# Router logits of the second gate sweep: two column-tiled half sums with the weights stationary, followed by a joining matmul

A Trainium2 kernel in raw Bass, reviewed for correctness before it was run.

## The reference

~~~python
import functools
import jax, jax.numpy as jnp
from jax import lax
import numpy as np
D_MODEL = 1024
BATCH = 1
SEQ = 2048
DEPTH = 1
DEC_BATCH = 8
DEC_SEQ = 4
PAST_LEN = 2048
PAGE_SIZE = 128
CHUNK = 128
A_GROUPS = 4
A_WIDTH = D_MODEL // 2
A_GROUP_DIM = A_WIDTH // A_GROUPS
HEAD_DIM = 64
B_HEADS = (D_MODEL // 2) // HEAD_DIM
B_KV_HEADS = 2
B_GROUP = B_HEADS // B_KV_HEADS
WINDOW = 128
ROPE_THETA = 10000.0
N_BRANCH = 2
N_GROUPS = 4
EXPERTS_PER_GROUP = 8
N_EXPERTS = N_GROUPS * EXPERTS_PER_GROUP
TOP_K = 2
EXPERT_HIDDEN = D_MODEL // 4
MOE_BLOCK = 128
EPS = 1e-6
Q_WIDTH = B_HEADS * HEAD_DIM
KV_WIDTH = B_KV_HEADS * HEAD_DIM
PROJ_SPLITS = [A_WIDTH, 2 * A_WIDTH, 2 * A_WIDTH + Q_WIDTH, 2 * A_WIDTH + Q_WIDTH + KV_WIDTH, 2 * A_WIDTH + Q_WIDTH + 2 * KV_WIDTH]
PROJ_COLS = 2 * A_WIDTH + Q_WIDTH + 2 * KV_WIDTH + N_BRANCH * D_MODEL
kernel_name = "gated_parallel_chunkmlp_swa_hmoe_step"
def rms_norm(x, g):
    x32 = x.astype(jnp.float32)
    y = x32 * lax.rsqrt(jnp.mean(x32 * x32, axis=-1, keepdims=True) + EPS)
    return (y * g.astype(jnp.float32)).astype(x.dtype)
def layer_norm(x, g, b):
    x32 = x.astype(jnp.float32)
    mu = jnp.mean(x32, axis=-1, keepdims=True)
    xc = x32 - mu
    y = xc * lax.rsqrt(jnp.mean(xc * xc, axis=-1, keepdims=True) + EPS)
    return (y * g.astype(jnp.float32) + b.astype(jnp.float32)).astype(x.dtype)
def adaln_params(c, w_ada, b_ada):
    m = jax.nn.silu(c) @ w_ada + b_ada
    return [p[:, None, :] for p in jnp.split(m, 6, axis=-1)]
def rope(x, positions):
    half = HEAD_DIM // 2
    inv = jnp.power(jnp.float32(ROPE_THETA), -2.0 * jnp.arange(half, dtype=jnp.float32) / HEAD_DIM)
    ang = positions.astype(jnp.float32)[:, None] * inv[None, :]
    cos = jnp.cos(ang)[:, None, :]
    sin = jnp.sin(ang)[:, None, :]
    x32 = x.astype(jnp.float32)
    x1, x2 = x32[..., :half], x32[..., half:]
    return jnp.concatenate([x1 * cos - x2 * sin, x2 * cos + x1 * sin], axis=-1).astype(x.dtype)
def sink_softmax(s, sink):
    m = jnp.maximum(jnp.max(s, axis=-1, keepdims=True), sink)
    e = jnp.exp(s - m)
    z = jnp.sum(e, axis=-1, keepdims=True) + jnp.exp(sink - m)
    return e / z
def chunk_spatial_gate(u, v_n, w_s, b_s):
    n, l, wd = v_n.shape
    nc = -(-l // CHUNK)
    lp = nc * CHUNK
    vp = jnp.pad(v_n, ((0, 0), (0, lp - l), (0, 0))).reshape(n, nc, CHUNK, A_GROUPS, A_GROUP_DIM)
    w = w_s * jnp.tril(jnp.ones((CHUNK, CHUNK), w_s.dtype))
    mixed = jnp.einsum('gij,ncjgd->ncigd', w, vp) + b_s.T[None, None, :, :, None]
    return u * mixed.reshape(n, lp, wd)[:, :l]
def swa_prompt(q, k, v, sinks):
    n, s_len, _, dh = q.shape
    nb = s_len // WINDOW
    qb = q.reshape(n, nb, WINDOW, B_KV_HEADS, B_GROUP, dh)
    kb = k.reshape(n, nb, WINDOW, B_KV_HEADS, dh)
    vb = v.reshape(n, nb, WINDOW, B_KV_HEADS, dh)
    prev = lambda t: jnp.concatenate([jnp.zeros_like(t[:, :1]), t[:, :-1]], axis=1)
    kk = jnp.concatenate([prev(kb), kb], axis=2)
    vv = jnp.concatenate([prev(vb), vb], axis=2)
    s = jnp.einsum('bnqhgd,bnkhd->bnhgqk', qb, kk).astype(jnp.float32) * (HEAD_DIM ** -0.5)
    qi = jnp.arange(WINDOW)[:, None]
    kj = jnp.arange(2 * WINDOW)[None, :]
    band = (kj >= qi) & (kj <= qi + WINDOW)
    not_first = jnp.arange(nb)[:, None, None] > 0
    valid = band[None] & (not_first | (kj >= WINDOW)[None])
    s = jnp.where(valid[None, :, None, None], s, -jnp.inf)
    sink = sinks.reshape(B_KV_HEADS, B_GROUP).astype(jnp.float32)[None, None, :, :, None, None]
    p = sink_softmax(s, sink)
    o = jnp.einsum('bnhgqk,bnkhd->bnqhgd', p.astype(vv.dtype), vv).reshape(n, s_len, B_HEADS * dh)
    cw = min(WINDOW, s_len)
    return o, k[:, s_len - cw:], v[:, s_len - cw:]
def swa_sample(q, k, v, cache_k, cache_v, sinks):
    n, t_len, _, dh = q.shape
    cw = cache_k.shape[1]
    kk = jnp.concatenate([cache_k.astype(k.dtype), k], axis=1)
    vv = jnp.concatenate([cache_v.astype(v.dtype), v], axis=1)
    qg = q.reshape(n, t_len, B_KV_HEADS, B_GROUP, dh)
    s = jnp.einsum('bqhgd,bkhd->bhgqk', qg, kk).astype(jnp.float32) * (HEAD_DIM ** -0.5)
    q_pos = PAST_LEN + jnp.arange(t_len)
    k_pos = jnp.concatenate([PAST_LEN - cw + jnp.arange(cw), PAST_LEN + jnp.arange(t_len)])
    diff = q_pos[:, None] - k_pos[None, :]
    valid = (diff >= 0) & (diff <= WINDOW)
    s = jnp.where(valid[None, None, None], s, -jnp.inf)
    sink = sinks.reshape(B_KV_HEADS, B_GROUP).astype(jnp.float32)[None, :, :, None, None]
    p = sink_softmax(s, sink)
    o = jnp.einsum('bhgqk,bkhd->bqhgd', p.astype(vv.dtype), vv).reshape(n, t_len, B_HEADS * dh)
    return o, k, v
def hier_route(h, w_rg, b_rg, w_re, b_re):
    lg = (h @ w_rg).astype(jnp.float32) + b_rg.astype(jnp.float32)
    pg = jax.nn.softmax(lg, axis=-1)
    g_sel = jnp.argmax(lg, axis=-1)
    p_top = jnp.take_along_axis(pg, g_sel[:, None], axis=-1)
    le = ((h @ w_re).astype(jnp.float32) + b_re.astype(jnp.float32)).reshape(-1, N_GROUPS, EXPERTS_PER_GROUP)
    le_g = jnp.take_along_axis(le, g_sel[:, None, None], axis=1)[:, 0]
    top_v, top_i = lax.top_k(le_g, TOP_K)
    wts = p_top * jax.nn.softmax(top_v, axis=-1)
    idx = (g_sel[:, None] * EXPERTS_PER_GROUP + top_i).astype(jnp.int32)
    return idx, wts
def routed_experts(h, idx, wts, w_gate, w_up, w_down):
    n, d = h.shape
    a = n * TOP_K
    flat_e = idx.reshape(-1)
    order = jnp.argsort(flat_e).astype(jnp.int32)
    sorted_e = flat_e[order]
    counts = jnp.zeros((N_EXPERTS,), jnp.int32).at[flat_e].add(1)
    padded = (counts + MOE_BLOCK - 1) // MOE_BLOCK * MOE_BLOCK
    pad_end = jnp.cumsum(padded)
    pad_start = pad_end - padded
    seg_start = jnp.cumsum(counts) - counts
    rank = jnp.arange(a, dtype=jnp.int32) - seg_start[sorted_e]
    dest = pad_start[sorted_e] + rank
    n_blocks = -(-a // MOE_BLOCK) + N_EXPERTS
    rows = n_blocks * MOE_BLOCK
    tok_sorted = order // TOP_K
    row_token = jnp.full((rows,), n, jnp.int32).at[dest].set(tok_sorted)
    block_expert = jnp.minimum(jnp.searchsorted(pad_end, jnp.arange(n_blocks, dtype=jnp.int32) * MOE_BLOCK, side='right'), N_EXPERTS - 1)
    h_pad = jnp.concatenate([h, jnp.zeros((1, d), h.dtype)], axis=0)
    xb = h_pad[row_token].reshape(n_blocks, MOE_BLOCK, d)
    def one_group(args):
        xg, e = args
        return (jax.nn.silu(xg @ w_gate[e]) * (xg @ w_up[e])) @ w_down[e]
    yb = lax.map(one_group, (xb, block_expert)).reshape(rows, d)
    y_sorted = yb[dest] * wts.reshape(-1)[order][:, None].astype(h.dtype)
    return jax.ops.segment_sum(y_sorted, tok_sorted, num_segments=n)
def layer_forward(x, c, positions, attn_fn, w_ada, b_ada, norm1_g, w_in, ln_v_g, ln_v_b, w_s, b_s, w_pa, w_pb, w_o, norm2_g, w_rg, b_rg, w_re, b_re, w_gate, w_up, w_down):
    n, l, d = x.shape
    shift1, scale1, gate1, shift2, scale2, gate2 = adaln_params(c, w_ada, b_ada)
    h = rms_norm(x, norm1_g) * (1 + scale1) + shift1
    u, v_a, q, k, v_b, gates = jnp.split(h @ w_in, PROJ_SPLITS, axis=-1)
    u = jax.nn.gelu(u)
    v_n = layer_norm(jax.nn.gelu(v_a), ln_v_g, ln_v_b)
    out_a = chunk_spatial_gate(u, v_n, w_s, b_s)
    q = rope(q.reshape(n, l, B_HEADS, HEAD_DIM), positions)
    k = rope(k.reshape(n, l, B_KV_HEADS, HEAD_DIM), positions)
    v_b = v_b.reshape(n, l, B_KV_HEADS, HEAD_DIM)
    out_b, k_rows, v_rows = attn_fn(q, k, v_b)
    g = jax.nn.sigmoid(gates.astype(jnp.float32)).astype(x.dtype)
    g_a, g_b = jnp.split(g, N_BRANCH, axis=-1)
    merged = g_a * (out_a @ w_pa) + g_b * (out_b @ w_pb)
    x = x + gate1 * (merged @ w_o)
    h2 = (rms_norm(x, norm2_g) * (1 + scale2) + shift2).reshape(n * l, d)
    idx, wts = hier_route(h2, w_rg, b_rg, w_re, b_re)
    y = routed_experts(h2, idx, wts, w_gate, w_up, w_down).reshape(n, l, d)
    x = x + gate2 * y
    return x, k_rows, v_rows, v_n
def setup_inputs(seed: int = 0) -> dict:
    key = jax.random.key(seed)
    ks = jax.random.split(key, 32)
    f32 = jnp.float32
    def nrm(k, shape, scale=1.0):
        return jax.random.normal(k, shape, f32) * scale
    L = DEPTH
    D = D_MODEL
    cw = min(WINDOW, PAST_LEN)
    return {
        'x_prompt': nrm(ks[0], (BATCH, SEQ, D)),
        'x_sample': nrm(ks[1], (DEC_BATCH, DEC_SEQ, D)),
        'cache_k': nrm(ks[2], (L, DEC_BATCH, cw, B_KV_HEADS, HEAD_DIM)),
        'cache_v': nrm(ks[3], (L, DEC_BATCH, cw, B_KV_HEADS, HEAD_DIM)),
        'c_prompt': nrm(ks[4], (BATCH, D)),
        'c_sample': nrm(ks[5], (DEC_BATCH, D)),
        'w_ada': nrm(ks[6], (L, D, 6 * D), 0.5 * D ** -0.5),
        'b_ada': nrm(ks[7], (L, 6 * D), 0.02),
        'norm1_g': 1.0 + nrm(ks[8], (L, D), 0.02),
        'w_in': nrm(ks[9], (L, D, PROJ_COLS), D ** -0.5),
        'ln_v_g': 1.0 + nrm(ks[10], (L, A_WIDTH), 0.02),
        'ln_v_b': nrm(ks[11], (L, A_WIDTH), 0.02),
        'w_s': nrm(ks[12], (L, A_GROUPS, CHUNK, CHUNK), CHUNK ** -0.5),
        'b_s': 1.0 + nrm(ks[13], (L, A_GROUPS, CHUNK), 0.02),
        'attn_sinks': nrm(ks[14], (L, B_HEADS), 0.5),
        'w_pa': nrm(ks[15], (L, A_WIDTH, D), A_WIDTH ** -0.5),
        'w_pb': nrm(ks[16], (L, Q_WIDTH, D), Q_WIDTH ** -0.5),
        'w_o': nrm(ks[17], (L, D, D), D ** -0.5),
        'norm2_g': 1.0 + nrm(ks[18], (L, D), 0.02),
        'w_rg': nrm(ks[19], (L, D, N_GROUPS), D ** -0.5),
        'b_rg': nrm(ks[20], (L, N_GROUPS), 0.01),
        'w_re': nrm(ks[21], (L, D, N_EXPERTS), D ** -0.5),
        'b_re': nrm(ks[22], (L, N_EXPERTS), 0.01),
        'w_gate': nrm(ks[23], (L, N_EXPERTS, D, EXPERT_HIDDEN), D ** -0.5),
        'w_up': nrm(ks[24], (L, N_EXPERTS, D, EXPERT_HIDDEN), D ** -0.5),
        'w_down': nrm(ks[25], (L, N_EXPERTS, EXPERT_HIDDEN, D), EXPERT_HIDDEN ** -0.5),
        'normf_g': 1.0 + nrm(ks[26], (D,), 0.02),
    }
def reference(x_prompt, x_sample, cache_k, cache_v, c_prompt, c_sample, w_ada, b_ada, norm1_g, w_in, ln_v_g, ln_v_b, w_s, b_s, attn_sinks, w_pa, w_pb, w_o, norm2_g, w_rg, b_rg, w_re, b_re, w_gate, w_up, w_down, normf_g):
    xp, xs = x_prompt, x_sample
    pos_p = jnp.arange(xp.shape[1])
    pos_s = PAST_LEN + jnp.arange(xs.shape[1])
    kp_list, vp_list, ks_list, vs_list, cv_list = [], [], [], [], []
    for l in range(DEPTH):
        lw = (w_ada[l], b_ada[l], norm1_g[l], w_in[l], ln_v_g[l], ln_v_b[l], w_s[l], b_s[l], w_pa[l], w_pb[l], w_o[l], norm2_g[l], w_rg[l], b_rg[l], w_re[l], b_re[l], w_gate[l], w_up[l], w_down[l])
        prompt_attn = functools.partial(swa_prompt, sinks=attn_sinks[l])
        sample_attn = functools.partial(swa_sample, cache_k=cache_k[l], cache_v=cache_v[l], sinks=attn_sinks[l])
        xp, kp, vp, _ = layer_forward(xp, c_prompt, pos_p, prompt_attn, *lw)
        xs, k_s, v_s, cv_s = layer_forward(xs, c_sample, pos_s, sample_attn, *lw)
        kp_list.append(kp)
        vp_list.append(vp)
        ks_list.append(k_s)
        vs_list.append(v_s)
        cv_list.append(cv_s)
    y_prompt = rms_norm(xp, normf_g)
    y_sample = rms_norm(xs, normf_g)
    k_prompt = jnp.stack(kp_list)
    v_prompt = jnp.stack(vp_list)
    k_sample = jnp.stack(ks_list)
    v_sample = jnp.stack(vs_list)
    chunk_v_sample = jnp.stack(cv_list)
    return (y_prompt, y_sample, k_prompt, v_prompt, k_sample, v_sample, chunk_v_sample)
_drawn_inputs = setup_inputs
def setup_inputs(seed=0):
    import zlib
    import numpy as np
    out = dict(_drawn_inputs(seed))
    spreads = {}
    factors = {'cache_k': 2.884,
     'norm1_g': 2.69,
     'ln_v_g': 2.686,
     'ln_v_b': 2.755,
     'b_s': 8.0,
     'attn_sinks': 63.882,
     'norm2_g': 5.338,
     'b_rg': 8.0,
     'b_re': 8.0,
     'normf_g': 7.669}
    for name, (base, spread) in spreads.items():
        noise = np.random.default_rng([zlib.crc32(name.encode()), seed]).standard_normal(out[name].shape)
        drawn = base * np.exp(spread * noise) if base else spread * noise
        out[name] = __import__('jax').numpy.asarray(drawn.astype(out[name].dtype))
    for name, factor in factors.items():
        out[name] = (out[name] * factor).astype(out[name].dtype)
    return out
~~~

## The kernel before

This version passed the check below.

Parts that the change does not touch are left out, as marked.

~~~python
from contextlib import ExitStack
import numpy as np
import concourse.bass as bass
from concourse import mybir
F32 = mybir.dt.float32
F32R = mybir.dt.float32r
I32 = mybir.dt.int32
U32 = mybir.dt.uint32
ALU = mybir.AluOpType
ACT = mybir.ActivationFunctionType
AX_X = mybir.AxisListType.X
P = 128
D = 1024
KD = D // P
SEQ = 2048
PAST = 2048
DEC_B, DEC_T = 8, 4
MS = DEC_B * DEC_T
NT = SEQ // P
TOKENS = SEQ + MS
AW = 512
GROUPS_A = 4
HD = 64
NH = 8
NKV = 2
NC = NH // NKV
WIN = 128
N_GROUPS, PER_GROUP = 4, 8
NE = N_GROUPS * PER_GROUP
EH = 256
HALF = HD // 2
EPS = 1e-6
MIX_COLS = 2 * AW + NH * HD + 2 * NKV * HD
GATE_A, GATE_B = MIX_COLS, MIX_COLS + D
MASKED = -1.0e30
REGION = (TOKENS + P - 1) // P * P
MAX_BLOCKS = (2 * TOKENS + NE * P) // P
TABLE = (NE + 1) * REGION + P
ROUTE_STEPS = 18
RING = 4
# ... lines 41 to 50 left out
def constants():
    inv = np.power(10000.0, -2.0 * np.arange(HALF) / HD).astype(np.float32)
    pos = np.concatenate([np.arange(SEQ), np.tile(PAST + np.arange(DEC_T), DEC_B)]).astype(np.float32)
# ... lines 54 to 75 left out
def program(nc, a, outs):
    stack = ExitStack()
    with stack:
        def dram(name, shape, dt=F32):
            return nc.dram_tensor(name, shape, dt).ap()
# ... lines 81 to 91 left out
        kept = {
            "counts": stack.enter_context(nc.sbuf_tensor("expert_counts", [P, NE], F32)),
            "ident": stack.enter_context(nc.sbuf_tensor("identity", [P, P], F32)),
            "c_t": stack.enter_context(nc.sbuf_tensor("silu_c_T", [P, KD, 1 + DEC_B], F32)),
# ... lines 96 to 106 left out
def tools(nc, ctx):
    def sb(name, shape, dt=F32):
        return ctx.enter_context(nc.sbuf_tensor(name, shape, dt))
# ... lines 110 to 114 left out
    def sem(name):
        used.append(nc.alloc_semaphore(name))
# ... lines 117 to 121 left out
def banks(nc, ctx, name):
    return [ctx.enter_context(nc.psum_tensor(f"{name}{n}", [P, 512], F32)) for n in range(8)]
# ... lines 124 to 128 left out
def sweep_mixers(nc, a, s, kept, outs):
    k_prompt, v_prompt, k_sample, v_sample, chunk_v = outs[2:]
    with ExitStack() as ctx:
# ... lines 132 to 135 left out
        with nc.sbuf_tensor("w_mix_raw", [P, KD, MIX_COLS], F32) as w_raw:
            pass
        w_lo = sb("w_mix_lo", [P, KD, MIX_COLS], F32R)
        with nc.sbuf_tensor("w_ada_slices", [P, KD - 1, 2 * D], F32) as w_ada:
# ... lines 140 to 206 left out
        S = NT
        R = 1 + DEC_B
# ... lines 209 to 219 left out
        HQ = NKV * NC * DEC_T
# ... lines 221 to 227 left out
        def _(sp):
            sp.dma_start(c_rows[0:1, :], a["c_prompt"]).then_inc(c_in, 16)
            sp.dma_start(c_rows[1:R, :], a["c_sample"]).then_inc(c_in, 16)
            sp.dma_start(kept["ident"][:, :], a["ident"]).then_inc(ident_in, 16)
            for k in range(KD):
                sp.dma_start(slices[k], a["w_ada"][0, k * P:(k + 1) * P, 0:2 * D]).then_inc(ada_in[k], 16)
            sp.dma_start(x[:, :], a["x_prompt"][0, 0:P, :]).then_inc(x_in, 16)
            sp.wait_ge(zeroed, 4)
            for j in range(4):
                rows = slice(32 * j, 32 * j + R)
                sp.dma_start(ada[rows, :], a["b_ada"][0:1, j * 512:(j + 1) * 512].to_broadcast([R, 512])).then_inc(bias_in, 16)
                if j >= 2:
                    sp.dma_start(gains[rows, :], a["norm1_g"][0:1, (j - 2) * 512:(j - 1) * 512].to_broadcast([R, 512])).then_inc(bias_in, 16)
            for k in range(KD):
                sp.dma_start(w_raw[:, k, :], a["w_in"][0, k * P:(k + 1) * P, 0:MIX_COLS]).then_inc(raw_in[k], 16)
# ... lines 243 to 389 left out
        def _(act):
# ... lines 391 to 402 left out
            def keep_k(i):
                act.wait_ge(scored, i + 1)
                nc.scalar.copy(kT[:, 0, :], kT[:, 1, :]).then_inc(k_moved, 1)
            def keep_v(i, first):
                if not first:
                    act.wait_ge(pv_done, i)
                nc.scalar.copy(vv[:, 0, :], vv[:, 1, :]).then_inc(v_moved, 1)
                act.wait_ge(v_moved, i * 2 + 1)
                nc.scalar.copy(vv[:, 1, :], vv[:, 2, :]).then_inc(v_moved, 1)
            def back_probs(i):
                act.wait_ge(p_turned, i + 1)
# ... lines 414 to 416 left out
            def back_out(i):
                act.wait_ge(pv_done, i + 1)
                if not isinstance(i, int) or i > 0:
                    act.wait_ge(stored_ob, i * 16)
                nc.scalar.copy(obT[:, 0, :], ps[4][:, :]).then_inc(obT_hi, 1)
            def values(i, m, first):
                act.wait_ge(kv_done, i + 1)
                if not first:
                    act.wait_ge(v_moved, i * 2)
                nc.scalar.copy(vv[0:m, 2, :], ps[1 if first else 2][0:m, 128:256]).then_inc(vb_ready, 1)
            def gelu_v(i, m):
                act.wait_ge(v_done, i + 1)
                nc.scalar.activation(v[0:m, :], ps[3][0:m, :], ACT.Gelu_apprx_tanh).then_inc(v_gelu, 1)
            def turned(i, m, first):
                act.wait_ge(qk_turned, i + 1)
                nc.scalar.copy(qT[:, :, 0:m], ps[0][:, :].rearrange("p (k m) -> p k m", m=P)[:, :, 0:m]).then_inc(qT_ready, 1)
                if not first:
                    act.wait_ge(k_moved, i)
                nc.scalar.copy(kT[:, 1, 0:m], ps[1][:, 0:m]).then_inc(kT_ready, 1)
            def gelu_u(i, m, first):
                act.wait_ge(u_done, i + 1)
# ... lines 438 to 440 left out
            def out_a(i, first):
                act.wait_ge(oa_turned, i + 1)
                if not first:
                    act.wait_ge(stored_oa, i * 16)
                nc.scalar.copy(oaT[:, 0, :], ps[2][:, :]).then_inc(oaT_hi, 1)
            def softmax(i):
                for h in range(NH):
# ... lines 448 to 451 left out
            def tile(i, first=False, m_next=P):
# ... lines 453 to 457 left out
                if first:
                    act.wait_ge(ws_turned, 1)
                    nc.scalar.copy(wsT[:, :, :], ps[6][:, :].rearrange("p (g i) -> p g i", i=P)).then_inc(wsT_ready, 1)
                    nc.scalar.copy(wsT_s[:, :, :], ps[7][0:MS, 0:4 * MS].rearrange("p (g i) -> p g i", i=MS)).then_inc(wsT_ready, 1)
                else:
                    back_out(i - 1)
# ... lines 464 to 469 left out
            def high_w(k):
                act.wait_ge(raw_in[k], 16)
                nc.scalar.copy(w_hi[:, k, :], w_raw[:, k, :]).then_inc(w_hi_ready, 1)
            act.wait_ge(c_in, 32)
            nc.scalar.activation(c_tanh, c_rows, ACT.Tanh, scale=0.5).then_inc(c_tanhed, 1)
# ... lines 475 to 479 left out
            for k in range(2, KD):
                high_w(k)
                if k >= KD - 4:
                    n = k - (KD - 4)
                    part, j = ((0, 2), (0, 3), (1, 0), (1, 1))[n]
                    act.wait_ge(d_norm if n < 2 else h_ready, 1)
                    nc.scalar.copy(mod[:, part, (j % 2) * 512:(j % 2 + 1) * 512], ps[4 + j][:, :]).then_inc(mod_ready, 1)
            square(1, P)
            tile(0, True)
# ... lines 489 to 719 left out
        def _(pe):
# ... lines 721 to 836 left out
            for j in (2, 3, 0, 1):
                rows = slice(32 * j, 32 * j + 32)
                nc.tensor.matmul(ps[4 + j][:, :], chosen[rows, j, :], ada[rows, :], start=True, stop=True,
                                 tile_position=(32 * j, 0)).then_inc(spread, 1)
            turn_h(0, P, True)
            tile(0, P, True)
# ... lines 843 to 859 left out
            for b in range(DEC_B):
                rows = slice(b % 4 * HQ, (b % 4 + 1) * HQ)
                nc.tensor.matmul(ps[4 + b // 4][rows, 0:P], q_apart[:, b, :], ckT[:, b, :], start=True, stop=True,
                                 tile_position=(0, b % 4 * HQ))
                last = nc.tensor.matmul(ps[4 + b // 4][rows, P:P + DEC_T], q_apart[:, b, :], kT[:, 1, b * DEC_T:(b + 1) * DEC_T],
                                        start=True, stop=True, tile_position=(0, b % 4 * HQ))
            last.then_inc(smp_scored, 1)
            pe.wait_ge(smp_dve, 13)
# ... lines 868 to 882 left out
def gate_a(nc, a, s, kept, sem, ps, weights, shared):
    with ExitStack() as ctx:
        sb = lambda name, shape, dt=F32: ctx.enter_context(nc.sbuf_tensor(name, shape, dt))
        w, raw, raw_in, raw_hi, raw_lo, raw_used, sample_T, quarter = weights
        Q = D // 4
        KW = KD + 8
# ... lines 889 to 892 left out
        R = 1 + DEC_B
        PARTS = (GATE1, SHIFT2, SCALE2, GATE2)
# ... lines 895 to 911 left out
        def on_sync(sp):
# ... lines 913 to 919 left out
            def load(i, par):
                if not isinstance(i, int) or i > 2:
                    sp.wait_ge(pb_done, i - 1)
                load_h(i - 1, par)
# ... lines 924 to 968 left out
        def on_scalar(act):
            def high(ks):
                for k in ks:
                    act.wait_ge(raw_in[k], landed(k))
                    nc.scalar.copy(w(0, k), raw(k)).then_inc(raw_hi, 1)
            high(range(KD + 4))
            act.wait_ge(raw_used, KD)
            nc.scalar.activation(tg[:, 0:Q], ps[4][:, 0:Q], ACT.Tanh, scale=0.5).then_inc(tanhed, 1)
            high(range(KD + 4, KW))
            act.wait_ge(raw_used, KW)
            nc.scalar.copy(pb[:, 0, 0:Q], ps[6][:, 0:Q]).then_inc(pb_ready, 1)
            def tile(i, par, second):
                act.wait_ge(gated, i + 1)
# ... lines 982 to 984 left out
                last.then_inc(tanhed, 1)
                if isinstance(i, int) and i == NT:
                    shared["split_gate"](act)
                act.wait_ge(pb_done, i + 1)
                if second is not None:
                    act.wait_ge(stored_pb[par], second)
                for n in range(2):
                    last = nc.scalar.copy(pb[:, par, n * 512:(n + 1) * 512], ps[4 + n][:, :])
                last.then_inc(pb_ready, 1)
            tile(1, 1, None)
# ... lines 995 to 998 left out
        def on_vector(dve):
# ... lines 1000 to 1032 left out
            for half in range(2):
                dve.wait_ge(ada_done, NT - 1 + half)
                at = slice(half * 512, (half + 1) * 512)
                for j in range(4):
                    rows = slice(32 * j, 32 * j + R)
                    nc.vector.tensor_tensor(sums[rows, at], ps[6 + half][rows, :], sums[rows, at], ALU.add).then_inc(ada_rows, 1)
            dve.wait_ge(ada_rows, 8)
            rows = slice(32 * PARTS.index(SCALE2), 32 * PARTS.index(SCALE2) + R)
            nc.vector.scalar_tensor_tensor(out=sums[rows, :], in0=sums[rows, :], scalar=1.0, in1=gain[rows, :],
                                           op0=ALU.add, op1=ALU.mult).then_inc(ada_scaled, 1)
            tile(NT, 0, 16 * NT // 2)
        def on_tensor(pe):
# ... lines 1045 to 1067 left out
            def sample(k):
                pe.wait_ge(raw_in[k], landed(k))
                bank, first, last = (4, 0, KD - 1) if k < KD else (7, KD, KD + 3) if k < KD + 4 else (6, KD + 4, KW - 1)
                for j in range(4):
                    done = nc.tensor.matmul(ps[bank][j * MS:(j + 1) * MS, 0:Q], sample_T[:, k, :], raw(k)[:, j * Q:(j + 1) * Q],
                                            start=(k == first), stop=(k == last), tile_position=(0, j * MS))
                    if j == 2 and k == last:
                        done.then_inc((gated, pa_done, pb_done)[(KD - 1, KD + 3, KW - 1).index(k)], 1)
                done.then_inc(raw_used, 1)
# ... lines 1077 to 1096 left out
            def condition(i, half, landed, first=False, last=False):
                pe.wait_ge(wc_in[half], landed)
                pe.wait_ge(c_ready, i + 1)
                for j in range(4):
                    done = nc.tensor.matmul(ps[6 + half][32 * j:32 * j + R, :], c_now[half][:, :], wc[half][:, j, :],
                                            start=first, stop=last, tile_position=(0, 32 * j))
                done.then_inc(ada_done, 1)
            first_tiles()
# ... lines 1105 to 1117 left out
def gate_b(nc, a, s, kept, sem, ps, weights, shared, small, ready, early):
    with ExitStack() as ctx:
        sb = lambda name, shape, dt=F32: ctx.enter_context(nc.sbuf_tensor(name, shape, dt))
        KW = 2 * KD
        w, raw, raw_in, raw_hi, raw_lo, raw_used, sample_T, quarter = weights
        Q = D // 4
        used = lambda k: 32 if k >= KD + 4 else 16
        tg = sb("tanh_b", [P, D])
        mb = sb("merged", [P, D])
        hb = sb("h_parts_b", [P, 2 * D], F32R)
        mT = [sb(f"merged_T_{n}", [P, D], F32R) for n in ("hi", "lo")]
        ma = sb("ma_b", [P, D])
        pb = sb("pb_b", [P, D])
        mods = sb("mod_b", [P, 3, D])
        x = sb("x_b", [P, D])
        h2T = sb("h2_T", [P, D])
        xo = sb("attn_out", [P, D])
        h2 = sb("h2_b", [P, D])
        wr = sb("w_router", [P, KD, N_GROUPS + NE])
        rb = sb("b_router", [P, N_GROUPS + NE])
        before = sb("before", [P, P])
        ones = sb("ones", [P, P])
        half = kept["half"]
        FILL = 3 * TABLE // (2 * P)
        assert 3 * TABLE % (2 * P) == 0 and FILL % 3 == 0 and FILL <= D
        empty = h2T[:, 0:FILL].bitcast(I32)
        tb = sb("rms_b", [P, 8])
        r = sb("route", [P, 256])
        idx8 = sb("route_idx", [P, 8], U32)
        slots, slots_l = [sb(f"route_slots{n}", [P, 2], U32) for n in ("", "_last")]
        rec, rec_l = [sb(f"slot_record{n}", [P, 2, 3], I32) for n in ("", "_last")]
# ... lines 1149 to 1154 left out
        pieces = lambda m: [slice(n * 512, (n + 1) * 512) for n in range(2)] if m == P else [slice(0, Q)]
        turned_rows = lambda m, k: slice(k * P, (k + 1) * P) if m == P else slice(k % 2 * P + k // 2 * MS, k % 2 * P + k // 2 * MS + MS)
        is_last = lambda i: isinstance(i, int) and i == NT
        assert 4 * MS == P and KD * MS == Q
        o_done, scattered, counted = ready["o_done"], ready["scattered"], ready["counted"]
        stored_x1, stored_h2 = ready["stored_x1"], ready["stored_h2"]
        const_in, tables_in, setup = sem("gb_const"), sem("gb_tables"), sem("gb_setup")
        h_in, m_in, x_in = sem("gb_h_in"), sem("gb_m_in"), sem("gb_x_in")
        gated, tanhed, merged = sem("gb_gate"), sem("gb_tanh"), sem("gb_merged")
        m_turned, mT_hi, mT_lo = sem("gb_m_turned"), sem("gb_mT_hi"), sem("gb_mT_lo")
        x1_step, x1_ready, x1_sumsq, root = sem("gb_x1_step"), sem("gb_x1"), sem("gb_sumsq"), sem("gb_root")
        mean, gate1_halved, gate_weighted = sem("gb_mean"), sem("gb_ready_consts"), sem("gb_gated_b")
        h2_step, h2_ready, h2_turned, h2T_ready = sem("gb_h2_step"), sem("gb_h2"), sem("gb_h2_turned"), sem("gb_h2T")
        logits, r_step, g_diff, g_exp, v_diff, v_exp = [sem(f"gb_{n}") for n in ("logits", "r_step", "g_diff", "g_exp", "v_diff", "v_exp")]
        chosen, ranked, slot_ready = sem("gb_chosen"), sem("gb_ranked"), sem("gb_slots")
        k_step = sem("gb_rank_step")
        filled = sem("gb_filled")
        sample_in, quartered, rows_added, rows_copied = [sem(f"gb_{n}") for n in ("sample_in", "quarters", "rows_added", "rows_copied")]
        passed = sem("gb_waits_passed")
        def split_weights(act, ks):
            for k in ks:
                act.wait_ge(raw_in[k], landed(k))
                nc.scalar.copy(w(0, k), raw(k)).then_inc(raw_hi, 1)
        landed = lambda k: used(k) + 16
        shared["split_gate"] = lambda act: split_weights(act, range(KD))
        def on_sync(sp):
            def slice_in(k):
                if k == 0:
                    sp.wait_ge(shared["gated"], NT + 1)
                if k == KD:
                    sp.wait_ge(shared["pa_done"], NT + 1)
# ... lines 1186 to 1205 left out
            def stores(i, m=P):
                at = lambda rows: rows[bass.ds((i - 1) * P, P), :] if m == P else rows[NT * P:NT * P + MS, :].rearrange("r (j c) -> j r c", j=4)
                sp.wait_ge(x1_ready, i + 1)
                sp.dma_start(at(s["x1"]), x[:, 0:wide(m)]).then_inc(stored_x1, 16)
# ... lines 1210 to 1238 left out
                load_h(i + 2)
                load_m(i + 2)
                stores(i)
                load_x(i + 1)
            stores(NT - 1)
            load_x(NT)
            early(sp, gated)
            stores(NT)
        def on_gpsimd(pool):
            pool.wait_ge(shared["ada_stored"], 64)
            pool.memset(half[:, :], -0.5).then_inc(setup, 1)
            pool.memset(ones[:, :], 1.0).then_inc(setup, 1)
            fields = empty.rearrange("p (c f) -> p c f", f=3)
            pool.memset(fields[:, :, 0:2], 2 * TOKENS).then_inc(setup, 1)
            pool.memset(fields[:, :, 2:3], 0).then_inc(setup, 1)
            pool.memset(kept["counts"][:, :], 0.0).then_inc(setup, 1)
            pool.dma_start(wr[:, :, 0:N_GROUPS], a["w_rg"][0].rearrange("(k p) c -> p k c", p=P)).then_inc(tables_in, 16)
            pool.dma_start(wr[:, :, N_GROUPS:], a["w_re"][0].rearrange("(k p) c -> p k c", p=P)).then_inc(tables_in, 16)
            pool.dma_start(rb[:, 0:N_GROUPS], a["b_rg"][0:1, :].to_broadcast([P, N_GROUPS])).then_inc(tables_in, 16)
            pool.dma_start(rb[:, N_GROUPS:], a["b_re"][0:1, :].to_broadcast([P, NE])).then_inc(tables_in, 16)
            pool.dma_start(small[:, :], a["small"]).then_inc(tables_in, 16)
            pool.dma_start(before[:, :], a["before"]).then_inc(tables_in, 16)
            pool.wait_ge(setup, 5)
            pool.wait_ge(h_in, 32)
            table = s["table"].rearrange("(p n c) f -> p n (c f)", p=P, n=2)
            for n in range(2):
                pool.dma_start(table[:, n, :], empty).then_inc(filled, 16)
            pool.wait_ge(filled, 32)
            def rms(i, m):
                if m == P:
                    wait_apart(pool, x1_sumsq, i + 1, passed)
                else:
                    pool.wait_ge(rows_copied, 1)
                at = 0 if m == P else 3
                pool.tensor_scalar(tb[:, 1:2], tb[:, at:at + 1], 1.0 / D, EPS, ALU.mult, ALU.add).then_inc(mean, 1)
# ... lines 1274 to 1291 left out
        def on_scalar(act):
# ... lines 1293 to 1303 left out
            def split(i, m, first=False):
# ... lines 1305 to 1307 left out
                for n in range(2):
                    at = slice(n * 512, (n + 1) * 512)
                    last = nc.scalar.copy(mT[0][:, at], ps[2 + n][:, :]) if m == P else None
                (last or nc.scalar.copy(mT_s, ps[2][:, 0:Q])).then_inc(mT_hi, 1)
            def square(i, m):
                act.wait_ge(x1_ready, i + 1)
                if not isinstance(i, int) or i > 0:
                    act.wait_ge(h2_turned, i)
                    act.wait_ge(stored_h2, i * 16)
                nc.scalar.activation(h2[:, 0:wide(m)], x[:, 0:wide(m)], ACT.Square, accum_out=tb[:, 0:1]).then_inc(x1_sumsq, 1)
                if m == MS:
                    act.wait_ge(rows_added, 1)
                    nc.scalar.copy(tb[:, 3:4], ps[5][:, 0:1]).then_inc(rows_copied, 1)
            def h2_out(i, m):
                act.wait_ge(h2_turned, i + 1)
                if not isinstance(i, int) or i > 0:
                    act.wait_ge(logits, i)
                for n, at in enumerate(pieces(m)):
                    last = nc.scalar.copy(h2T[:, at], ps[4 + n][:, 0:at.stop - at.start])
                last.then_inc(h2T_ready, 1)
            def route(i, m):
                act.wait_ge(g_diff, i + 1)
                nc.scalar.activation(r[0:m, 44:48], r[0:m, 40:44], ACT.Exp, accum_out=r[0:m, 48:49]).then_inc(g_exp, 1)
                act.wait_ge(v_diff, i + 1)
                nc.scalar.activation(r[0:m, 50:51], r[0:m, 49:50], ACT.Exp).then_inc(v_exp, 1)
            gate(0, MS, True)
            split(0, MS, True)
            gate(1, P)
            act.wait_ge(filled, 32)
            def frame(i, m=P, m1=P, m2=P, before=P):
                if m1:
                    split(i + 1, m1)
                square(i, m)
                if before:
                    route(i - 1, before)
                if m2:
                    gate(i + 2, m2)
                h2_out(i, m)
            frame(0, m=MS, before=0)
            frame(1, before=MS)
            with act.Fori(2, NT - 1) as i:
                frame(i)
            frame(NT - 1, m2=0)
            frame(NT, m1=0, m2=0)
            route(NT, P)
        def on_vector(dve):
            def low(ks):
                for k in ks:
                    dve.wait_ge(raw_hi, KW + k + 1)
                    dve.wait_ge(raw_used, KW + k + 1)
                    nc.vector.tensor_tensor(w(1, k), raw(k), w(0, k).bitcast(F32), ALU.subtract).then_inc(raw_lo, 1)
            def constants_ready():
                dve.wait_ge(const_in, 16 * 15)
                dve.wait_ge(tables_in, 16 * 6)
                dve.wait_ge(setup, 5)
                nc.vector.tensor_scalar(mods[:, 0, :], mods[:, 0, :], 0.5, None, ALU.mult).then_inc(gate1_halved, 1)
                nc.vector.tensor_scalar(mods_s[:, 0, :], mods_s[:, 0, :], 0.5, None, ALU.mult).then_inc(gate1_halved, 1)
                nc.vector.tensor_scalar(idf[:, :], small[:, 40:41], float(NT * P), None, ALU.add).then_inc(gate1_halved, 1)
                nc.vector.tensor_reduce(quarters[:, 0:MS], kept["ident"][:, :].rearrange("p (j r) -> p r j", j=4), AX_X, ALU.add).then_inc(quartered, 1)
                dve.wait_ge(quartered, 1)
                nc.vector.tensor_copy(quarters[:, MS:].rearrange("p (j r) -> p j r", j=3),
                                      quarters[:, 0:MS].unsqueeze(1).to_broadcast([P, 3, MS])).then_inc(quartered, 1)
                dve.wait_ge(gate1_halved, 3)
            def gate(i, m, first=False):
                dve.wait_ge(tanhed, i + 1)
                at = slice(0, wide(m))
                dve.wait_ge(sample_in if m == MS else m_in, 32 if m == MS else i * 32)
                a_rows, b_rows = (ma, pb) if m == P else (ma_s, pb_s)
                nc.vector.scalar_tensor_tensor(out=tg[:, at], in0=tg[:, at], scalar=1.0, in1=b_rows[:, at],
                                               op0=ALU.add, op1=ALU.mult).then_inc(gate_weighted, 1)
                dve.wait_ge(gate_weighted, i + 1)
                if not first:
                    dve.wait_ge(m_turned, i)
                nc.vector.tensor_tensor(mb[:, at], tg[:, at], a_rows[:, at], ALU.add).then_inc(merged, 1)
            def split(i):
# ... lines 1383 to 1404 left out
                nc.vector.tensor_tensor(h2[:, at], h2[:, at], g[:, 2, :], ALU.add).then_inc(h2_ready, 1)
            def route(i, m, between=None):
                c = Count(i, ROUTE_STEPS)
                def step(instruction):
                    instruction.then_inc(r_step, 1)
                    if c.n == 8:
                        wait_apart(dve, r_step, c.next(), passed)
                    else:
                        dve.wait_ge(r_step, c.next())
                lg, le = r[0:m, 0:4], r[0:m, 4:36]
                gm, pr, pm, oh = r[0:m, 36:37], r[0:m, 52:56], r[0:m, 37:38], r[0:m, 56:60]
                dve.wait_ge(logits, i + 1)
                step(nc.vector.tensor_tensor(r[0:m, 0:36], ps[4][0:m, 0:36], rb[0:m, :], ALU.add))
                step(nc.vector.tensor_reduce(gm, lg, AX_X, ALU.max))
                nc.vector.tensor_scalar(r[0:m, 40:44], lg, gm, None, ALU.subtract).then_inc(g_diff, 1)
                step(nc.vector.scalar_tensor_tensor(out=pr, in0=lg, scalar=gm, in1=small[0:m, 32:36], op0=ALU.is_equal, op1=ALU.mult))
                step(nc.vector.tensor_reduce(pm, pr, AX_X, ALU.max))
                step(nc.vector.tensor_scalar(oh, pr, pm, None, ALU.is_equal))
                step(nc.vector.tensor_tensor(r[0:m, 64:96].rearrange("p (g e) -> p g e", g=N_GROUPS), le.rearrange("p (g e) -> p g e", g=N_GROUPS),
                                             oh.unsqueeze(2).to_broadcast([m, N_GROUPS, PER_GROUP]), ALU.mult))
                step(nc.vector.tensor_reduce(r[0:m, 96:104], r[0:m, 64:96].rearrange("p (g e) -> p e g", g=N_GROUPS), AX_X, ALU.add))
                if between is not None:
                    between()
                step(nc.vector.tensor_tensor(r[0:m, 60:64], oh, small[0:m, 36:40], ALU.mult))
                step(nc.vector.tensor_reduce(r[0:m, 38:39], r[0:m, 60:64], AX_X, ALU.add))
# ... lines 1430 to 1446 left out
            def rank(i, m):
# ... lines 1448 to 1452 left out
                at, row = (slots_l, rec_l) if is_last(i) else (slots, rec)
                if not isinstance(i, int) or 0 < i < NT:
                    dve.wait_ge(scattered, i * 32)
                step(nc.vector.tensor_copy(row[0:m, :, 0], idf[0:m, :].to_broadcast([m, 2])))
# ... lines 1457 to 1476 left out
            def frame(i, m=P, m1=P, m2=P, before=P):
# ... lines 1478 to 1480 left out
                else:
                    route(i - 1, before, lambda: norm(i, m, mods))
                if m1 and before:
                    route(i - 1, before)
                if m2:
                    gate(i + 2, m2)
                if m1 and not m2:
                    residual(i + 1, m1, mods)
                if before:
                    rank(i - 1, before)
                if m1 and m2:
                    residual(i + 1, m1, mods)
            frame(0, m=MS, before=0)
# ... lines 1494 to 1500 left out
        def on_tensor(pe):
            ident = kept["ident"]
            def slice_of(bank, lhs, k0, k):
                for n in range(2):
# ... lines 1505 to 1514 left out
            def sample(bank, lhs, k0, k, done):
                pe.wait_ge(raw_in[k0 + k], landed(k0 + k))
                for j in range(4):
                    last = nc.tensor.matmul(ps[bank][j * MS:(j + 1) * MS, 0:Q], lhs, raw(k0 + k)[:, j * Q:(j + 1) * Q],
                                            start=(k == 0), stop=(k == KD - 1), tile_position=(0, j * MS))
                    if j == 2 and k == KD - 1:
                        last.then_inc(done, 1)
                last.then_inc(raw_used, 1)
# ... lines 1523 to 1536 left out
            def turn(i, m, src, bank, done):
                for k in range(wide(m) // P):
                    last = nc.tensor.transpose(ps[bank + k // 4][:, (k % 4) * P:(k % 4 + 1) * P], src[:, k * P:(k + 1) * P], ident[:, :])
                last.then_inc(done, 1)
            def turn_m(i, m):
                pe.wait_ge(merged, i + 1)
                if not isinstance(i, int) or i > 2:
                    pe.wait_ge(counted, i - 2)
                turn(i, m, mb, 2, m_turned)
# ... lines 1546 to 1550 left out
            def sample_out():
                pe.wait_ge(mT_hi, 1)
                for k in range(KD):
                    sample(6, mT_s[:, turned_rows(MS, k)], KD, k, o_done)
            def add_rows():
                pe.wait_ge(x1_sumsq, 1)
                pe.wait_ge(quartered, 2)
                nc.tensor.matmul(ps[5][:, 0:1], quarters[:, :], tb[:, 0:1], start=True, stop=True).then_inc(rows_added, 1)
            def turn_h2(i, m):
                pe.wait_ge(h2_ready, i + 1)
                if not isinstance(i, int) or i > 0:
                    pe.wait_ge(chosen, i)
                turn(i, m, h2, 4, h2_turned)
            def route(i, m):
                pe.wait_ge(h2T_ready, i + 1)
                if isinstance(i, int) and i == 0:
                    pe.wait_ge(tables_in, 16 * 6)
                for k in range(KD):
                    last = nc.tensor.matmul(ps[4][0:m, 0:N_GROUPS + NE], h2T[:, turned_rows(m, k)], wr[:, k, :], start=(k == 0), stop=(k == KD - 1))
                last.then_inc(logits, 1)
            def rank(i, m):
                pe.wait_ge(chosen, i + 1)
                pe.wait_ge(mT_lo, min(i + 2, NT) if isinstance(i, int) else i + 2)
                nc.tensor.matmul(ps[2][0:m, 0:NE], before[0:m, 0:m], r[0:m, 192:224], start=True, stop=True)
                nc.tensor.matmul(ps[2][:, 32:32 + NE], ones[0:m, :], r[0:m, 192:224], start=True, stop=True).then_inc(ranked, 1)
            pe.wait_ge(shared["ma_ready"], NT + 1)
            pe.wait_ge(shared["tanhed"], NT + 1)
            first_gates()
            turn_m(0, MS)
            pe.wait_ge(shared["ada_rows"], 8)
            sample_out()
            turn_m(1, P)
            pe.wait_ge(shared["pb_ready"], NT + 1)
            def frame(i, m=P, m1=P, m2=P, before=P):
# ... lines 1585 to 1587 left out
                    out(i + 1)
                if m == MS:
                    add_rows()
                    out(i + 1, True)
                turn_h2(i, m)
                if before:
                    rank(i - 1, before)
                if m1 and m2 and m == P:
                    out(i + 1)
                route(i, m)
                if m2:
                    turn_m(i + 2, m2)
            frame(0, m=MS, before=0)
            frame(1, before=MS)
            with pe.Fori(2, NT - 1) as i:
                frame(i)
            frame(NT - 1, m2=0)
            frame(NT, m1=0, m2=0)
            rank(NT, P)
        return on_sync, on_gpsimd, on_scalar, on_vector, on_tensor
GU = KD * 2 * EH
DOWN = 2 * D
def load_gate_up(sp, a, ring, e, slot, done):
    ww = ring[:, slot * GU:(slot + 1) * GU].rearrange("p (k c) -> p k c", k=KD)
    one = lambda t: t[0, bass.ds(e, 1), :, :].rearrange("o (k p) h -> p (o k) h", p=P)
# ... lines 1613 to 1628 left out
def gate_places(nc):
    with ExitStack() as ctx:
        split, raws = [], []
        for m in ("gate", "out"):
            with nc.sbuf_tensor(f"w_{m}_raw", [P, KD, D], F32) as w_raw:
                raws.append(w_raw)
            lo, hi = [ctx.enter_context(nc.sbuf_tensor(f"w_{m}_{n}", [P, KD, D], F32R)) for n in ("lo", "hi")]
            split.append((hi, lo))
        sample_T = ctx.enter_context(nc.sbuf_tensor("sample_T", [P, 2 * KD, MS], F32))
        h_parts = ctx.enter_context(nc.sbuf_tensor("h_parts", [P, 2, 2 * D], F32R))
# ... lines 1639 to 1644 left out
def list_blocks(nc, kept, sem, ps, small, ready):
# ... lines 1646 to 1677 left out
    def on_tensor(pe):
        pe.wait_ge(listed, 1)
        for k in range(3):
            last = nc.tensor.matmul(ps[7][0:1, k * P:(k + 1) * P], f[:, 2 + k:3 + k], kept["ident"][:, :], start=True, stop=True)
        last.then_inc(moved, 1)
    return lists, ends_i, rest, on_vector, on_tensor
def late_rows(ring, spare):
    slot = lambda n: ring[:, n * GU:(n + 1) * GU].rearrange("p (k d) -> p k d", d=D)
    gates = [slot(1)[:, k, :] for k in range(3)]
    rows = [slot(n)[:, k, :] for n in (0, 2, 3) for k in range(4)] + [spare[:, k, :] for k in range(NT + 1 - 12)]
    return (lambda at, m: rows[at][0:m, :]), gates
def experts(nc, a, s, kept, sb, sem, ps, ring, downs, listing, ready, outs):
    lists, ends, rest_cell = listing
    HG = GU // 2
# ... lines 1692 to 1712 left out
    NB, NX, NS = 4, 8, 12
# ... lines 1714 to 1726 left out
    PAIRS = MAX_BLOCKS // 2
    QUADS = MAX_BLOCKS // 4
    LAST = (5, 6, 4)
    TOTAL, REST = 3, 4
    half = lambda slot: {5: 1, 6: 0, 4: 1}.get(slot, slot % 2)
    weight = lambda slot: rec[:, slot, 1:2].bitcast(F32)
    def listed(eng, field, b):
# ... lines 1734 to 1737 left out
        at = field * P + b
        ap = lists[0:1, at:at + 1] if isinstance(at, int) else lists[0:1, bass.ds(at, 1)]
        return eng.value_load(ap, min_val=(0, 1, 0)[field], max_val=(RING - 1, NE, TABLE - P)[field])
    def on_sync(sp):
# ... lines 1742 to 1747 left out
        def last_block(at):
            return sp.value_load(ends[0:1, at:at + 1] if isinstance(at, int) else ends[0:1, bass.ds(at, 1)], min_val=1, max_val=MAX_BLOCKS)
        sp.wait_ge(ready["o_done"], NT + 1)
        for e in range(2):
# ... lines 1752 to 1866 left out
    def on_scalar(act):
# ... lines 1868 to 1873 left out
        def turned(b, slot, more=True):
            par = slot % 2
            act.wait_ge(x_turned, b + 1)
            if not isinstance(b, int) or b > 1:
                act.wait_ge(gu, b - 1)
            for n in range(2):
# ... lines 1880 to 1883 left out
        def weights(b, par, parts=(0, 1)):
# ... lines 1885 to 1890 left out
            for n in parts:
                nc.scalar.copy(wg[par][0][:, n * HG:(n + 1) * HG], ring[:, bass.ds(slot * GU + n * HG, HG)]).then_inc(w_hi, 1)
        def silu(b, par):
            act.wait_ge(gu, b + 1)
# ... lines 1895 to 1901 left out
        def down_high(b):
            need, slot = listed(act, 1, b), listed(act, 0, b)
            act.wait_ge(d_ready, need)
            if not isinstance(b, int) or b > 0:
                act.wait_ge(down, b)
            nc.scalar.copy(wd[0][:, :], downs[:, bass.ds(slot * DOWN, D)]).then_inc(d_hi, 1)
        def weigh(b, slot, landed, before):
            act.wait_ge(down, b + 1)
# ... lines 1910 to 1917 left out
        for n in range(2):
            nc.scalar.copy(wg[0][0][:, n * HG:(n + 1) * HG], ring[:, n * HG:(n + 1) * HG]).then_inc(w_hi, 1)
        act.wait_ge(ready["lists"], 1)
        weights(1, 1)
# ... lines 1922 to 2167 left out
def finish(nc, a, s, kept, outs):
    with ExitStack() as ctx:
# ... lines 2170 to 2181 left out
        with ExitStack() as gates:
            gates.enter_context(nc.sbuf_tensor("place_of_gates", [P, 4 * KD * D + 2 * KD * MS], F32))
# ... lines 2184 to 2192 left out
        with nc.sbuf_tensor("late_x1", [P, NT + 1 - 12, D], F32) as ready["spare_rows"]:
# ... lines 2194 to 2225 left out
_INS = ["x_prompt", "x_sample", "cache_k", "cache_v", "c_prompt", "c_sample", "w_ada", "b_ada", "norm1_g", "w_in", "ln_v_g",
        "ln_v_b", "w_s", "b_s", "attn_sinks", "w_pa", "w_pb", "w_o", "norm2_g", "w_rg", "b_rg", "w_re", "b_re", "w_gate", "w_up",
        "w_down", "normf_g"]
_OUTS = [(1, SEQ, D), (DEC_B, DEC_T, D), (1, 1, WIN, NKV, HD), (1, 1, WIN, NKV, HD), (1, DEC_B, DEC_T, NKV, HD),
         (1, DEC_B, DEC_T, NKV, HD), (1, DEC_B, DEC_T, AW)]
def kernel(**inputs):
# ... lines 2232 to 2237 left out
    for n, v in arrays.items():
        a[n.split("_", 1)[1]] = nc.dram_tensor(n, v.shape, mybir.dt.from_np(v.dtype), kind="ExternalInput").ap()
    outs = [nc.dram_tensor(f"out_{i}", shape, F32, kind="ExternalOutput").ap() for i, shape in enumerate(_OUTS)]
# ... lines 2241 to 2244 left out
~~~

## The change

The router product now keeps the router weights stationary, padded to 64 columns, and streams the turned `h2T` past them. The two halves of the contraction run as two 64-column tiles of the PE array, each accumulating four chunks into its own half of the partitions of bank 5. ScalarE copies the two halves to SBUF. One small matmul against a 0/1 matrix `joins` then adds them and turns the logits back to token rows in bank 4, and it is issued after `turn_m(i + 2)` so that the copy is hidden.

~~~diff
--- before.py
+++ after.py
@@ -1132,9 +1132,12 @@
         x = sb("x_b", [P, D])
         h2T = sb("h2_T", [P, D])
         xo = sb("attn_out", [P, D])
         h2 = sb("h2_b", [P, D])
-        wr = sb("w_router", [P, KD, N_GROUPS + NE])
+        NR = N_GROUPS + NE
+        wr = sb("w_router", [P, KD, P // 2])
+        halves = sb("logit_halves", [P, P])
+        joins = sb("joins_halves", [P, NR])
         rb = sb("b_router", [P, N_GROUPS + NE])
         before = sb("before", [P, P])
         ones = sb("ones", [P, P])
         half = kept["half"]
@@ -1169,8 +1172,9 @@
         chosen, ranked, slot_ready = sem("gb_chosen"), sem("gb_ranked"), sem("gb_slots")
         k_step = sem("gb_rank_step")
         filled = sem("gb_filled")
         sample_in, quartered, rows_added, rows_copied = [sem(f"gb_{n}") for n in ("sample_in", "quarters", "rows_added", "rows_copied")]
+        halves_done, halves_out, joins_ready = sem("gb_halves"), sem("gb_halves_out"), sem("gb_joins")
         passed = sem("gb_waits_passed")
         def split_weights(act, ks):
             for k in ks:
                 act.wait_ge(raw_in[k], landed(k))
@@ -1247,19 +1251,20 @@
         def on_gpsimd(pool):
             pool.wait_ge(shared["ada_stored"], 64)
             pool.memset(half[:, :], -0.5).then_inc(setup, 1)
             pool.memset(ones[:, :], 1.0).then_inc(setup, 1)
+            pool.memset(wr[:, :, NR:], 0.0).then_inc(setup, 1)
             fields = empty.rearrange("p (c f) -> p c f", f=3)
             pool.memset(fields[:, :, 0:2], 2 * TOKENS).then_inc(setup, 1)
             pool.memset(fields[:, :, 2:3], 0).then_inc(setup, 1)
             pool.memset(kept["counts"][:, :], 0.0).then_inc(setup, 1)
             pool.dma_start(wr[:, :, 0:N_GROUPS], a["w_rg"][0].rearrange("(k p) c -> p k c", p=P)).then_inc(tables_in, 16)
-            pool.dma_start(wr[:, :, N_GROUPS:], a["w_re"][0].rearrange("(k p) c -> p k c", p=P)).then_inc(tables_in, 16)
+            pool.dma_start(wr[:, :, N_GROUPS:NR], a["w_re"][0].rearrange("(k p) c -> p k c", p=P)).then_inc(tables_in, 16)
             pool.dma_start(rb[:, 0:N_GROUPS], a["b_rg"][0:1, :].to_broadcast([P, N_GROUPS])).then_inc(tables_in, 16)
             pool.dma_start(rb[:, N_GROUPS:], a["b_re"][0:1, :].to_broadcast([P, NE])).then_inc(tables_in, 16)
             pool.dma_start(small[:, :], a["small"]).then_inc(tables_in, 16)
             pool.dma_start(before[:, :], a["before"]).then_inc(tables_in, 16)
-            pool.wait_ge(setup, 5)
+            pool.wait_ge(setup, 6)
             pool.wait_ge(h_in, 32)
             table = s["table"].rearrange("(p n c) f -> p n (c f)", p=P, n=2)
             for n in range(2):
                 pool.dma_start(table[:, n, :], empty).then_inc(filled, 16)
@@ -1324,8 +1329,11 @@
                     act.wait_ge(logits, i)
                 for n, at in enumerate(pieces(m)):
                     last = nc.scalar.copy(h2T[:, at], ps[4 + n][:, 0:at.stop - at.start])
                 last.then_inc(h2T_ready, 1)
+            def halves_copied(i, m):
+                act.wait_ge(halves_done, i + 1)
+                nc.scalar.copy(halves[:, 0:m], ps[5][:, 0:m]).then_inc(halves_out, 1)
             def route(i, m):
                 act.wait_ge(g_diff, i + 1)
                 nc.scalar.activation(r[0:m, 44:48], r[0:m, 40:44], ACT.Exp, accum_out=r[0:m, 48:49]).then_inc(g_exp, 1)
                 act.wait_ge(v_diff, i + 1)
@@ -1342,8 +1350,9 @@
                     route(i - 1, before)
                 if m2:
                     gate(i + 2, m2)
                 h2_out(i, m)
+                halves_copied(i, m)
             frame(0, m=MS, before=0)
             frame(1, before=MS)
             with act.Fori(2, NT - 1) as i:
                 frame(i)
@@ -1358,16 +1367,17 @@
                     nc.vector.tensor_tensor(w(1, k), raw(k), w(0, k).bitcast(F32), ALU.subtract).then_inc(raw_lo, 1)
             def constants_ready():
                 dve.wait_ge(const_in, 16 * 15)
                 dve.wait_ge(tables_in, 16 * 6)
-                dve.wait_ge(setup, 5)
+                dve.wait_ge(setup, 6)
                 nc.vector.tensor_scalar(mods[:, 0, :], mods[:, 0, :], 0.5, None, ALU.mult).then_inc(gate1_halved, 1)
                 nc.vector.tensor_scalar(mods_s[:, 0, :], mods_s[:, 0, :], 0.5, None, ALU.mult).then_inc(gate1_halved, 1)
                 nc.vector.tensor_scalar(idf[:, :], small[:, 40:41], float(NT * P), None, ALU.add).then_inc(gate1_halved, 1)
                 nc.vector.tensor_reduce(quarters[:, 0:MS], kept["ident"][:, :].rearrange("p (j r) -> p r j", j=4), AX_X, ALU.add).then_inc(quartered, 1)
                 dve.wait_ge(quartered, 1)
                 nc.vector.tensor_copy(quarters[:, MS:].rearrange("p (j r) -> p j r", j=3),
                                       quarters[:, 0:MS].unsqueeze(1).to_broadcast([P, 3, MS])).then_inc(quartered, 1)
+                nc.vector.tensor_tensor(joins[:, :], kept["ident"][:, 0:NR], kept["ident"][:, P // 2:P // 2 + NR], ALU.add).then_inc(joins_ready, 1)
                 dve.wait_ge(gate1_halved, 3)
             def gate(i, m, first=False):
                 dve.wait_ge(tanhed, i + 1)
                 at = slice(0, wide(m))
@@ -1413,9 +1423,9 @@
                         dve.wait_ge(r_step, c.next())
                 lg, le = r[0:m, 0:4], r[0:m, 4:36]
                 gm, pr, pm, oh = r[0:m, 36:37], r[0:m, 52:56], r[0:m, 37:38], r[0:m, 56:60]
                 dve.wait_ge(logits, i + 1)
-                step(nc.vector.tensor_tensor(r[0:m, 0:36], ps[4][0:m, 0:36], rb[0:m, :], ALU.add))
+                step(nc.vector.tensor_tensor(r[0:m, 0:NR], ps[4][0:m, 0:NR], rb[0:m, :], ALU.add))
                 step(nc.vector.tensor_reduce(gm, lg, AX_X, ALU.max))
                 nc.vector.tensor_scalar(r[0:m, 40:44], lg, gm, None, ALU.subtract).then_inc(g_diff, 1)
                 step(nc.vector.scalar_tensor_tensor(out=pr, in0=lg, scalar=gm, in1=small[0:m, 32:36], op0=ALU.is_equal, op1=ALU.mult))
                 step(nc.vector.tensor_reduce(pm, pr, AX_X, ALU.max))
@@ -1564,11 +1574,20 @@
             def route(i, m):
                 pe.wait_ge(h2T_ready, i + 1)
                 if isinstance(i, int) and i == 0:
                     pe.wait_ge(tables_in, 16 * 6)
-                for k in range(KD):
-                    last = nc.tensor.matmul(ps[4][0:m, 0:N_GROUPS + NE], h2T[:, turned_rows(m, k)], wr[:, k, :], start=(k == 0), stop=(k == KD - 1))
-                last.then_inc(logits, 1)
+                for k in range(KD // 2):
+                    for j in range(2):
+                        rows = slice(j * P // 2, (j + 1) * P // 2)
+                        at = turned_rows(m, j * KD // 2 + k)
+                        last = nc.tensor.matmul(ps[5][rows, 0:m], wr[:, j * KD // 2 + k, :], h2T[:, at],
+                                                start=(k == 0), stop=(k == KD // 2 - 1), tile_position=(0, j * P // 2))
+                last.then_inc(halves_done, 1)
+            def join(i, m):
+                pe.wait_ge(halves_out, i + 1)
+                if isinstance(i, int) and i == 0:
+                    pe.wait_ge(joins_ready, 1)
+                nc.tensor.matmul(ps[4][0:m, 0:NR], halves[:, 0:m], joins[:, :], start=True, stop=True).then_inc(logits, 1)
             def rank(i, m):
                 pe.wait_ge(chosen, i + 1)
                 pe.wait_ge(mT_lo, min(i + 2, NT) if isinstance(i, int) else i + 2)
                 nc.tensor.matmul(ps[2][0:m, 0:NE], before[0:m, 0:m], r[0:m, 192:224], start=True, stop=True)
@@ -1596,8 +1615,9 @@
                     out(i + 1)
                 route(i, m)
                 if m2:
                     turn_m(i + 2, m2)
+                join(i, m)
             frame(0, m=MS, before=0)
             frame(1, before=MS)
             with pe.Fori(2, NT - 1) as i:
                 frame(i)
~~~

## The check

The check is the build for the chip, then a run in the instruction-level simulator with its race detector on. The run must end, and the outputs must be finite and agree with the reference within bounds. The ways it can end:

A. it passes
B. a data race: two accesses to the same memory (SBUF, PSUM or DRAM) that nothing orders, a PSUM bank conflict among them
C. a semaphore race: a wait that different increments can meet, or an increment or clear that is not ordered with a wait and can change what the wait sees
D. deadlock or hang: instructions wait on each other for ever, whether the build finds the cycle, the simulator stops, or the run times out
E. NaN or inf turns up in an output or on the way
F. wrong values: finite, but they differ from the reference by more than the check allows
G. a read of memory that was never written or still holds another tile's data, or an access out of bounds
H. the build refuses the kernel: no space, an operand or instruction that the hardware rules do not allow, or a check of the builder such as low-precision accumulation
I. the chip stops the program with an error

## The review, before the run

**Bank 5.** Before the route, `turn_h2(i)` fills banks 4 and 5 and ACT's `h2_out` empties them. PE's `route` starts after `pe.wait_ge(h2T_ready, i + 1)`, which the last of those copies raises. In frame 0 `add_rows` also uses `ps[5][:, 0:1]`. ACT reads it in `square` (`rows_copied`), before `h2_out`, and Pool's rms and the norm depend on it, so it is closed.

ACT's `halves_copied` waits for `halves_done`, raised by the last of eight in-order matmuls. The next writer of bank 5 is `turn_h2(i+1)`, which waits for `chosen >= i+1`. That follows DVE `route(i)`, `logits`, `join(i)` and `halves_out`. Safe.

**Bank 4.** `join` writes it after `halves_out`, hence after ACT's copies. DVE reads it after `logits`, and the next transpose waits for `chosen`. Safe.

**Written bits.** Two groups are open at once in bank 5, on rows 0:64 and 64:128. The Trainium skill's PSUM page puts the cleared region at bank × written quadrants, so each `start=(k == 0)` leaves the other half alone. `sample` already interleaves four column groups this way, also in fp32. Positions (0, 0) and (0, 64) match the output partitions.

**SBUF reuse.** `h2T` and `halves` are rewritten in frame i+1 only after `h2_out` has waited for `logits >= i+1`. `join(i)` raises that count, and it comes after `route(i)` on PE.

**Initialisation.** `pool.memset(wr[:, :, NR:], 0.0)` covers columns 36:64, and the DMAs cover 0:4 and 4:36, disjoint from it. PE waits only for `tables_in`, which does not cover the memset. The cover comes from DVE's `wait_ge(setup, 6)`. `constants_ready` must precede the first norm, because `add_rows` needs `quartered`, so `h2T_ready >= 1` carries the order. There are six memsets and both visible waits were raised to 6. `joins` is guarded by `joins_ready` on the first trip.

**Deadlock.** `logits(i)` now comes after `turn_m(i+2)`.
- That turn needs `merged >= i+3`: DVE `gate(i+2)`, in DVE frame i, fed by ACT `gate(i+2)`, which stands before `h2_out(i)`.
- It also needs `counted >= i`: DVE `rank(i-1)`, fed by PE `rank(i-1)` earlier in the same PE frame.
- DVE first needs `logits(i)` in frame i+1, so no cycle forms.
- ACT now blocks on `halves_done(i)`. PE needs only `out(i+1)` before that, fed by `split(i+1)`, already issued.
- Frame 0 waits for no `counted`; frame 1 waits for `counted >= 1`; frames NT-1 and NT skip the turn.

**Counts.** `halves_done`, `halves_out` and `logits` each rise by one per tile, 17 in all, from one engine each. The dynamic waits `i + 1` match.

**Values.** `j * KD // 2 + k` gives chunks 0–3 and 4–7. `turned_rows` takes the same index for both tile shapes. `joins[p, c]` is 1 where p = c or p = 64 + c; rows 36:63 and 100:127 hold exact zeros. With m = 32 only written columns are read. Only the summation order changes, so an expert choice could flip only at a near tie.

**Space and overlays.** `wr` grows by 896 bytes per partition, `halves` adds 512 and `joins` 144: 1552 bytes. The visible gate_b tensors come to about 64 KiB beside 130 KiB of weight places, against about 208 KiB usable. Three semaphores are added.

**Least trusted place.** The later small buffers (`rb`, `before`, `ones`, `r`) move upward. If gate_a's or the experts' buffers overlay them, only waits such as `pool.wait_ge(shared["ada_stored"], 64)` protect them. The parts left out hide the exact layout, but Pool's early writes all stand behind that wait.

A 80%, B 6%, C 2%, D 3%, E 1%, F 3%, G 1%, H 4%, I 0%

Forecast: A

## The result

The version passed the check. It also gave the right result on a Trainium2 chip.

## Which parts matter

Each of these was run through the same check:

- the change without its part at lines 1251 to 1256 (from `fields = empty.rearrange("p (c f) -> p c f", f=3)`) of the kernel before: was refused by the build ("AssertionError: in_.size() = 32768, out.size() = 61440 in_.shape = (128, 8, 32), out.shape = (128, 8, 60) /   line 106, in program: finish(nc, a, s, kept, outs) /   line 2223, in finish: @block.gpsimd")
- the change without its part at lines 1568 to 1600 (from `for k in range(KD):`) of the kernel before: was refused by the build ("AssertionError: matmul output free dimension mismatch: expected 64 (rhs free dimension), but got 36 /   line 2233, in _: b[4](pe) /   line 1610, in on_tensor: frame(0, m=MS, before=0)")

## Why

The check passed, and the result on the chip was right. What follows is what the code shows about why.

**Padding of `wr`.** Columns 36:64 are written only by `pool.memset(wr[:, :, NR:], 0.0)`. The two DMAs fill 0:4 and 4:36, so nothing overlaps. `pe.wait_ge(tables_in, 16 * 6)` does not cover the memset. The order comes from DVE: `dve.wait_ge(setup, 6)` stands before the `quartered` instructions, and PE's `add_rows()` in frame 0 holds `pe.wait_ge(quartered, 2)` before `route(0)`.

With the wider tile but no memset, rows 36:64 and 100:128 of the halves would come from padding that nothing in `gate_b` wrote. The zeros of `joins` would not mask a NaN there (not run).

**Two groups in bank 5.** `ps[5][rows, 0:m]` uses partitions 0:64 and 64:128, so each `start=(k == 0)` clears only its own quadrants. Had both halves lain side by side in columns of the same partitions, the start for j = 1 would have cleared the bits of j = 0. On the chip the k = 1 matmul of j = 0 would then have overwritten chunk 0 (not run).

The increment of `halves_done` sits on the eighth matmul only. That suffices because matmuls finish in program order (Trainium skill, "TensorE: Matmul & The Clock Gate").

**Reuse of banks 4 and 5.** ACT's `h2_out` raises `h2T_ready` after its last copy, and PE's `route` waits for it. In frame 0 `pieces(m)` is one slice, so `h2_out` reads only bank 4. Bank 5 then still held the `add_rows` result, which ACT copied in `square`, earlier in its own order and under `rows_copied`.

ACT reads bank 5 after `halves_done`. PE meanwhile runs `turn_m` into banks 2 and 3. `join` writes bank 4 only after `halves_out`. `turn_h2(i + 1)` waits for `chosen`, behind DVE's `logits` wait.

**Reuse of `halves` and `h2T`.** In the next frame ACT passes `act.wait_ge(logits, i)`, met by the previous `join`, before it writes either.

**Progress.** In PE's frame the order is `rank(i - 1)`, `route(i)`, `turn_m(i + 2)`, `join(i)`. `turn_m(i + 2)` waits for DVE's `gate(i + 2)` and `rank(i - 1)`, both in DVE's frame i. DVE first needs `logits` of tile i in its next frame. ACT's `halves_copied(i)` waits for `route(i)`, which stands before `turn_m` on PE. No cycle closes.

**Values.** `joins[p, c]` is 1 at p = c and p = 64 + c. `j * KD // 2 + k` picks the same chunk in `wr` and in `turned_rows`. `halves_done`, `halves_out` and `logits` each rise once per tile: frames 0, 1, 2 to 14, 15 and 16, 17 in all.

**The partial runs.** Both were refused over shapes. Without the new slice the DMA met 32 against 60 columns ("out.shape = (128, 8, 60)"). Without the new PE code the old matmul met "expected 64 (rhs free dimension), but got 36". They show that the DMA slice and the PE code have to match the new width of `wr`. They do not test the memset alone, any wait, or the place of `join`.

**Not settled.** No run removes a single wait, so the necessity of each is read from the code. The changed summation order was not run against near ties of experts beyond the inputs of the check. Nothing shown gives a time for either version.

## On a chip

A simulator pass leaves open whether the chip's written bits in bank 5 keep the two halves apart, and whether its timing opens an overlap that the simulated run did not have. The printed chip result was right, and "PSUM — Partial Sum Buffer" of the Trainium skill reports clearing per bank and written quadrant as measured on trn2. A different timing on another run rests on the waits in the code and on matmuls finishing in program order.

## The review in hindsight

The forecast was right. What decided it was tracing the memset of `wr` past `tables_in` to `dve.wait_ge(setup, 6)`, and working out the order of `turn_m(i + 2)` and `join(i)` across three engines.

Two steps were looser than the code allows. "Before the route, `turn_h2(i)` fills banks 4 and 5" does not hold for frame 0: `pieces(m)` yields one slice there and `h2_out` empties only bank 4. The route of tile 0 is therefore the next shown writer of bank 5 after `add_rows`, and only the `rows_copied` sentence that follows closes the case. "PE needs only `out(i+1)` before that" leaves out `rank(i - 1)`, which also stands between `turn_h2(i)` and `route(i)` and has waits of its own; the run ended, so nothing stalled there. Carrying the memset order through the norm and `h2T_ready` was sound; PE's own `pe.wait_ge(quartered, 2)`, which stands before `route(0)`, gives it more directly.

The overlay of later buffers, named as the place of least trust, produced no failure.

## What to carry to other kernels

When a tile is widened with padding, find the write that fills the padding and the wait that carries it to the reader; a wait on the DMAs into the same tile does not by itself cover a memset. When two accumulation groups that each begin with a start are open at once in one PSUM bank, check that they lie in different 32-partition quadrants, because a start clears the whole bank over the quadrants it writes. When an instruction is moved behind another that waits, list in each engine's code order what the earlier wait needs, and confirm that none of it needs the moved instruction.
